# Moving the differential-attention sub-norm gain from the token-major heads to the transposed evacuation in the tail

A Trainium2 kernel in raw Bass, reviewed for correctness before it was run.

## The reference

~~~python
import math
import jax
import jax.numpy as jnp
from jax import lax
import numpy as np
D_MODEL = 1024
BATCH = 1
SEQ = 1024
DEPTH = 1
DEC_BATCH = 8
DEC_SEQ = 1
PAST_LEN = 1024
PAGE_SIZE = 128
HEAD_DIM = 64
NSA_HEADS = 8
CMP_BLOCK = 32
SEL_BLOCK = 64
TOP_N = 16
WINDOW = 512
DIFF_HEADS = 4
DIFF_KV_HEADS = 2
DIFF_GROUP = DIFF_HEADS // DIFF_KV_HEADS
DIFF_VDIM = 2 * HEAD_DIM
NSA_WIDTH = NSA_HEADS * HEAD_DIM
DIFF_WIDTH = DIFF_HEADS * DIFF_VDIM
D_FF = ((8 * D_MODEL + 3 * 256 - 1) // (3 * 256)) * 256
Q_BLOCK = 128
CACHE_SIZES = (HEAD_DIM, HEAD_DIM, HEAD_DIM, HEAD_DIM, DIFF_KV_HEADS * 2 * HEAD_DIM, DIFF_KV_HEADS * DIFF_VDIM)
CACHE_W = sum(CACHE_SIZES)
WIN_W = 2 * HEAD_DIM
IN_SIZES = (NSA_WIDTH, CACHE_W, WIN_W, 3 * NSA_HEADS, DIFF_HEADS * 2 * HEAD_DIM, 2 * D_MODEL)
IN_W = sum(IN_SIZES)
FORCE_SCORE = 1e9
NEG_INF = -1e30
EPS = 1e-6
kernel_name = 'nsa_diffattn_gated_merge_step'
def _offsets(sizes):
    out, acc = [], 0
    for s in sizes[:-1]:
        acc += s
        out.append(acc)
    return out
def _w_buf():
    return min(WINDOW, PAST_LEN)
def _rms(x, g):
    xf = x.astype(jnp.float32)
    y = xf * lax.rsqrt(jnp.mean(xf * xf, axis=-1, keepdims=True) + EPS)
    return (y * g.astype(jnp.float32)).astype(x.dtype)
def _alibi(n):
    return 2.0 ** (-8.0 * jnp.arange(1, n + 1, dtype=jnp.float32) / n)
def _masked_softmax(s, mask):
    s = jnp.where(mask, s, NEG_INF)
    m = jnp.max(s, axis=-1, keepdims=True)
    e = jnp.where(mask, jnp.exp(s - m), 0.0)
    return e / jnp.maximum(jnp.sum(e, axis=-1, keepdims=True), 1e-30)
def _sdpa(q, k, v, dist, mask, slopes):
    s = jnp.einsum('...qhd,...kd->...hqk', q, k, preferred_element_type=jnp.float32) * (HEAD_DIM ** -0.5)
    s = s - slopes[:, None, None] * dist.astype(jnp.float32)[..., None, :, :]
    p = _masked_softmax(s, mask[..., None, :, :])
    o = jnp.einsum('...hqk,...kv->...qhv', p.astype(v.dtype), v)
    return o, p
def _map_query_blocks(fn, q_pos, q):
    B, T = q.shape[:2]
    qb = min(Q_BLOCK, T)
    nb = -(-T // qb)
    pad = nb * qb - T
    pos_b = jnp.pad(q_pos, (0, pad), mode='edge').reshape(nb, qb)
    q_b = jnp.pad(q, [(0, 0), (0, pad)] + [(0, 0)] * (q.ndim - 2))
    q_b = jnp.moveaxis(q_b.reshape(B, nb, qb, *q.shape[2:]), 1, 0)
    out = lax.map(lambda args: fn(*args), (pos_b, q_b))
    out = jnp.moveaxis(out, 0, 1)
    return out.reshape(B, nb * qb, *out.shape[3:])[:, :T]
def _append(past, new, total):
    parts = [new] if past is None else [past, new]
    k = sum(p.shape[1] for p in parts)
    if total > k:
        parts.append(jnp.zeros((new.shape[0], total - k, new.shape[2]), new.dtype))
    return jnp.concatenate(parts, axis=1) if len(parts) > 1 else parts[0]
def _window_banded(q, k, v, slopes):
    B, T, H, D = q.shape
    qb = min(Q_BLOCK, T)
    nb = T // qb
    span = qb + WINDOW
    kp = jnp.pad(k, ((0, 0), (WINDOW, 0), (0, 0)))
    vp = jnp.pad(v, ((0, 0), (WINDOW, 0), (0, 0)))
    idx = jnp.arange(nb)[:, None] * qb + jnp.arange(span)[None, :]
    kpos = idx - WINDOW
    qpos = jnp.arange(T).reshape(nb, qb)
    dist = qpos[:, :, None] - kpos[:, None, :]
    mask = (dist >= 0) & (dist < WINDOW) & (kpos[:, None, :] >= 0)
    o, _ = _sdpa(q.reshape(B, nb, qb, H, D), kp[:, idx], vp[:, idx], dist, mask, slopes)
    return o.reshape(B, T, H, v.shape[-1])
def _layer(x, c, past_parts, past_win, pos0, lam_init, w):
    B, T, _ = x.shape
    f32 = jnp.float32
    mod = jnp.einsum('bd,de->be', jax.nn.silu(c), w['w_ada']) + w['b_ada']
    sh1, sc1, ga1, sh2, sc2, ga2 = jnp.split(mod[:, None, :], 6, axis=-1)
    h = _rms(x, w['norm1_g']) * (1.0 + sc1) + sh1
    z = h @ w['w_in']
    q_nsa, kv_new, win_new, nsa_gl, q_dif, merge_l = jnp.split(z, _offsets(IN_SIZES), axis=-1)
    q_pos = pos0 + jnp.arange(T)
    new_parts = jnp.split(kv_new, _offsets(CACHE_SIZES), axis=-1)
    pasts = [None] * len(CACHE_SIZES) if past_parts is None else past_parts
    K = T + (0 if past_parts is None else past_parts[0].shape[1])
    k_pos = jnp.arange(K)
    slopes_a = _alibi(NSA_HEADS)
    knorm = w['nsa_k_norm']
    qn = _rms(q_nsa.reshape(B, T, NSA_HEADS, HEAD_DIM), w['nsa_q_norm'])
    Kp = -(-K // SEL_BLOCK) * SEL_BLOCK
    ck, cv, sk, sv = [_append(p, n, Kp) for p, n in zip(pasts[:4], new_parts[:4])]
    n_cmp, n_sel = Kp // CMP_BLOCK, Kp // SEL_BLOCK
    n_top = min(TOP_N, n_sel)
    kc = jnp.einsum('bnld,l->bnd', ck.reshape(B, n_cmp, CMP_BLOCK, HEAD_DIM) + w['nsa_cmp_pe'], w['nsa_cmp_wk'])
    vc = jnp.einsum('bnld,l->bnd', cv.reshape(B, n_cmp, CMP_BLOCK, HEAD_DIM), w['nsa_cmp_wv'])
    kc = _rms(kc, knorm[0])
    cmp_end = jnp.arange(n_cmp) * CMP_BLOCK + (CMP_BLOCK - 1)
    ks = _rms(sk, knorm[1]).reshape(B, n_sel, SEL_BLOCK, HEAD_DIM)
    vs = sv.reshape(B, n_sel, SEL_BLOCK, HEAD_DIM)
    blk = jnp.arange(n_sel)
    def nsa_block(qp, qb):
        nq = qp.shape[0]
        dist_c = qp[:, None] - cmp_end[None, :]
        o_c, p_c = _sdpa(qb, kc, vc, dist_c, dist_c >= 0, slopes_a)
        imp = p_c.sum(axis=1).reshape(B, nq, n_sel, SEL_BLOCK // CMP_BLOCK).sum(-1)
        forced = (blk[None, :] == (qp // SEL_BLOCK)[:, None]) | (blk[None, :] == 0)
        score = jnp.where(forced, FORCE_SCORE, imp)
        score = jnp.where(blk[None, :] * SEL_BLOCK <= qp[:, None], score, -1.0)
        _, idx = lax.top_k(score, n_top)
        kg = jax.vmap(lambda a, i: a[i])(ks, idx).reshape(B, nq, n_top * SEL_BLOCK, HEAD_DIM)
        vg = jax.vmap(lambda a, i: a[i])(vs, idx).reshape(B, nq, n_top * SEL_BLOCK, HEAD_DIM)
        pos_g = (idx[..., None] * SEL_BLOCK + jnp.arange(SEL_BLOCK)).reshape(B, nq, n_top * SEL_BLOCK)
        dist_s = (qp[None, :, None] - pos_g)[:, :, None, :]
        o_s, _ = _sdpa(qb[:, :, None], kg, vg, dist_s, dist_s >= 0, slopes_a)
        return jnp.stack([o_c, o_s[:, :, 0]], axis=-2)
    o_cs = _map_query_blocks(nsa_block, q_pos, qn)
    w_buf = _w_buf() if past_win is None else past_win.shape[1]
    base = jnp.zeros((B, w_buf, WIN_W), x.dtype) if past_win is None else past_win
    win_all = jnp.concatenate([base, win_new], axis=1)
    win_state = win_all[:, -w_buf:]
    kw, vw = jnp.split(win_all, 2, axis=-1)
    kw = _rms(kw, knorm[2])
    if past_win is None:
        o_w = _window_banded(qn, kw[:, w_buf:], vw[:, w_buf:], slopes_a)
    else:
        wpos = pos0 - w_buf + jnp.arange(w_buf + T)
        dist_w = q_pos[:, None] - wpos[None, :]
        mask_w = (dist_w >= 0) & (dist_w < WINDOW) & (wpos[None, :] >= 0)
        o_w, _ = _sdpa(qn, kw, vw, dist_w, mask_w, slopes_a)
    g = jax.nn.sigmoid(nsa_gl.reshape(B, T, NSA_HEADS, 3, 1))
    o_a = g[..., 0, :] * o_cs[..., 0, :] + g[..., 1, :] * o_cs[..., 1, :] + g[..., 2, :] * o_w
    y_a = o_a.reshape(B, T, NSA_WIDTH) @ w['w_br_nsa']
    slopes_b = _alibi(DIFF_HEADS).reshape(DIFF_KV_HEADS, DIFF_GROUP)
    dk, dv = [_append(p, n, K) for p, n in zip(pasts[4:], new_parts[4:])]
    qd = _rms(q_dif.reshape(B, T, DIFF_KV_HEADS, DIFF_GROUP, 2, HEAD_DIM), w['diff_q_norm'])
    kd = _rms(dk.reshape(B, K, DIFF_KV_HEADS, 2, HEAD_DIM), w['diff_k_norm'])
    vd = dv.reshape(B, K, DIFF_KV_HEADS, DIFF_VDIM)
    lq1, lk1, lq2, lk2 = [w['diff_lambda'][i].astype(f32) for i in range(4)]
    lam = jnp.exp(jnp.sum(lq1 * lk1)) - jnp.exp(jnp.sum(lq2 * lk2)) + lam_init
    def diff_block(qp, qb):
        dist = qp[:, None] - k_pos[None, :]
        s = jnp.einsum('bqngmd,bknmd->bngmqk', qb, kd, preferred_element_type=f32) * (HEAD_DIM ** -0.5)
        s = s - slopes_b[:, :, None, None, None] * dist.astype(f32)
        p = _masked_softmax(s, dist >= 0)
        a = p[:, :, :, 0] - lam * p[:, :, :, 1]
        return jnp.einsum('bngqk,bknv->bqngv', a.astype(vd.dtype), vd)
    o_b = _map_query_blocks(diff_block, q_pos, qd)
    o_b = _rms(o_b, w['diff_subln']) * (1.0 - lam_init)
    y_b = o_b.reshape(B, T, DIFF_WIDTH) @ w['w_br_diff']
    g_a, g_b = jnp.split(jax.nn.sigmoid(merge_l), 2, axis=-1)
    x = x + ga1 * ((g_a * y_a + g_b * y_b) @ w['w_out'])
    h2 = _rms(x, w['norm2_g']) * (1.0 + sc2) + sh2
    u_gate, u_val = jnp.split(h2 @ w['w_ffn_in'], 2, axis=-1)
    x = x + ga2 * ((jax.nn.silu(u_gate) * u_val) @ w['w_ffn_out'])
    return x, kv_new, win_state
def setup_inputs(seed: int = 0) -> dict:
    key = jax.random.key(seed)
    ks = jax.random.split(key, 26)
    f32 = jnp.float32
    n_pages = PAST_LEN // PAGE_SIZE
    n_used = DEC_BATCH * n_pages
    n_phys = n_used + n_used // 4
    w_buf = min(WINDOW, PAST_LEN)
    L = DEPTH
    def nrm(k, shape, scale):
        return scale * jax.random.normal(k, shape, f32)
    def gain(k, shape):
        return 1.0 + 0.05 * jax.random.normal(k, shape, f32)
    page_table = jax.random.permutation(ks[4], n_phys)[:n_used].reshape(DEC_BATCH, n_pages).astype(jnp.int32)
    return {
        'x_prompt': nrm(ks[0], (BATCH, SEQ, D_MODEL), 1.0),
        'x_sample': nrm(ks[1], (DEC_BATCH, DEC_SEQ, D_MODEL), 1.0),
        'cache_kv': nrm(ks[2], (L, n_phys, PAGE_SIZE, CACHE_W), 1.0),
        'state_win_kv': nrm(ks[3], (L, DEC_BATCH, w_buf, WIN_W), 1.0),
        'page_table': page_table,
        'c_prompt': nrm(ks[5], (BATCH, D_MODEL), 1.0),
        'c_sample': nrm(ks[6], (DEC_BATCH, D_MODEL), 1.0),
        'w_ada': nrm(ks[7], (L, D_MODEL, 6 * D_MODEL), 0.5 * D_MODEL ** -0.5),
        'b_ada': nrm(ks[8], (L, 6 * D_MODEL), 0.05),
        'norm1_g': gain(ks[9], (L, D_MODEL)),
        'norm2_g': gain(ks[10], (L, D_MODEL)),
        'w_in': nrm(ks[11], (L, D_MODEL, IN_W), D_MODEL ** -0.5),
        'nsa_q_norm': gain(ks[12], (L, HEAD_DIM)),
        'nsa_k_norm': gain(ks[13], (L, 3, HEAD_DIM)),
        'nsa_cmp_wk': (1.0 + 0.1 * jax.random.normal(ks[14], (L, CMP_BLOCK), f32)) / CMP_BLOCK,
        'nsa_cmp_wv': (1.0 + 0.1 * jax.random.normal(ks[15], (L, CMP_BLOCK), f32)) / CMP_BLOCK,
        'nsa_cmp_pe': nrm(ks[16], (L, CMP_BLOCK, HEAD_DIM), 0.1),
        'diff_q_norm': gain(ks[17], (L, HEAD_DIM)),
        'diff_k_norm': gain(ks[18], (L, HEAD_DIM)),
        'diff_lambda': nrm(ks[19], (L, 4, HEAD_DIM), 0.1),
        'diff_subln': gain(ks[20], (L, DIFF_VDIM)),
        'w_br_nsa': nrm(ks[21], (L, NSA_WIDTH, D_MODEL), NSA_WIDTH ** -0.5),
        'w_br_diff': nrm(ks[22], (L, DIFF_WIDTH, D_MODEL), DIFF_WIDTH ** -0.5),
        'w_out': nrm(ks[23], (L, D_MODEL, D_MODEL), D_MODEL ** -0.5),
        'w_ffn_in': nrm(ks[24], (L, D_MODEL, 2 * D_FF), D_MODEL ** -0.5),
        'w_ffn_out': nrm(ks[25], (L, D_FF, D_MODEL), D_FF ** -0.5),
    }
def reference(x_prompt, x_sample, cache_kv, state_win_kv, page_table, c_prompt, c_sample,
              w_ada, b_ada, norm1_g, norm2_g, w_in, nsa_q_norm, nsa_k_norm, nsa_cmp_wk, nsa_cmp_wv,
              nsa_cmp_pe, diff_q_norm, diff_k_norm, diff_lambda, diff_subln, w_br_nsa, w_br_diff,
              w_out, w_ffn_in, w_ffn_out):
    n_pages = page_table.shape[1]
    past_len = n_pages * PAGE_SIZE
    dec_b = x_sample.shape[0]
    bounds = [0] + _offsets(CACHE_SIZES) + [CACHE_W]
    xp, xs = x_prompt, x_sample
    kv_p, kv_s, win_p, win_s = [], [], [], []
    for l in range(DEPTH):
        w = {
            'w_ada': w_ada[l], 'b_ada': b_ada[l], 'norm1_g': norm1_g[l], 'norm2_g': norm2_g[l],
            'w_in': w_in[l], 'nsa_q_norm': nsa_q_norm[l], 'nsa_k_norm': nsa_k_norm[l],
            'nsa_cmp_wk': nsa_cmp_wk[l], 'nsa_cmp_wv': nsa_cmp_wv[l], 'nsa_cmp_pe': nsa_cmp_pe[l],
            'diff_q_norm': diff_q_norm[l], 'diff_k_norm': diff_k_norm[l], 'diff_lambda': diff_lambda[l],
            'diff_subln': diff_subln[l], 'w_br_nsa': w_br_nsa[l], 'w_br_diff': w_br_diff[l],
            'w_out': w_out[l], 'w_ffn_in': w_ffn_in[l], 'w_ffn_out': w_ffn_out[l],
        }
        lam_init = 0.8 - 0.6 * math.exp(-0.3 * l)
        past_parts = [cache_kv[l, page_table, :, a:b].reshape(dec_b, past_len, b - a)
                      for a, b in zip(bounds[:-1], bounds[1:])]
        xp, kvp, wp = _layer(xp, c_prompt, None, None, 0, lam_init, w)
        xs, kvs, ws = _layer(xs, c_sample, past_parts, state_win_kv[l], past_len, lam_init, w)
        kv_p.append(kvp)
        kv_s.append(kvs)
        win_p.append(wp)
        win_s.append(ws)
    return (xp, xs, jnp.stack(kv_p), jnp.stack(kv_s), jnp.stack(win_p), jnp.stack(win_s))
_drawn_inputs = setup_inputs
def setup_inputs(seed=0):
    import zlib
    import numpy as np
    out = dict(_drawn_inputs(seed))
    spreads = {}
    factors = {'norm2_g': 3.795,
     'nsa_q_norm': 8.0,
     'nsa_k_norm': 8.0,
     'nsa_cmp_wk': 8.0,
     'nsa_cmp_wv': 52.611,
     'nsa_cmp_pe': 8.0,
     'diff_q_norm': 8.0,
     'diff_k_norm': 8.0,
     'diff_lambda': 4.974,
     'diff_subln': 7.887}
    for name, (base, spread) in spreads.items():
        noise = np.random.default_rng([zlib.crc32(name.encode()), seed]).standard_normal(out[name].shape)
        drawn = base * np.exp(spread * noise) if base else spread * noise
        out[name] = jnp.asarray(drawn.astype(out[name].dtype))
    for name, factor in factors.items():
        out[name] = (out[name] * factor).astype(out[name].dtype)
    return out
~~~

## The kernel before

This version passed the check below.

Parts that the change does not touch are left out, as marked.

~~~python
from contextlib import ExitStack
import numpy as np
from collections import namedtuple
import concourse.bass as bass
from concourse import mybir
F32 = mybir.dt.float32
F32R = mybir.dt.float32r
I32 = mybir.dt.int32
ALU = mybir.AluOpType
ACT = mybir.ActivationFunctionType
AX = mybir.AxisListType
ds = bass.ds
P = 128
D = 1024
KD = D // P
SEQ = 1024
TT = SEQ // P
NDEC = 8
NTOK = SEQ + NDEC
NC9 = NDEC + 1
HD = 64
NH = 8
NDH = 4
WINDOW = 512
PAST = 1024
PAGE = 128
NPAGE = PAST // PAGE
D_FF = 2816
EPS = 1e-6
NEG = -1e30
LAM_INIT = 0.8 - 0.6 * 1.0
C_QN, C_CK, C_CV, C_SK, C_SV, C_DK, C_DV, C_WK, C_WV, C_G, C_QD, C_M = np.cumsum(
    [0, 512, 64, 64, 64, 64, 256, 256, 64, 64, 24, 512]).tolist()
ZW = C_M
CACHE_W = 768
ZCH = 324
NZCH = ZW // ZCH
MC = 2 * D
TCH = NTOK // 3
assert ZCH * NZCH == ZW and TCH * 3 == NTOK
class Scope:
# ... lines 42 to 46 left out
    def __exit__(self, *a):
        if self.sems and a[0] is None:
            for x in Scope.cleared:
                self.nc.release_semaphore(x)
# ... lines 51 to 54 left out
    def sb(self, name, shape, dt=F32, side=None):
        return self.stack.enter_context(self.nc.sbuf_tensor(f"{self.tag}_{name}", shape, dt, side=side or self.side))
    def ps(self, name, shape, dt=F32):
        return self.stack.enter_context(self.nc.psum_tensor(f"{self.tag}_{name}", shape, dt))
    def sem(self, name):
        self.sems.append(self.nc.alloc_semaphore(f"{self.tag}_{name}"))
        return self.sems[-1]
    def pool_sem(self, name):
        return self.nc.alloc_semaphore(f"{self.tag}_{name}")
def f32(ap):
    return ap.bitcast(F32)
def modulation_and_h(nc, io, g):
    WC = 256
    NMOD = 6 * D // WC
    ZC = ZW // 8
    NZ = ZW // ZC
    RAWS, SPLITS = 3, 3
# ... lines 72 to 307 left out
Z_AHEAD = 4
Z_ORDER = [4, 5, 0, 1, 2, 3]
def project_token_major(nc, io, g, a):
    NM6 = ZW // ZCH
    ORDER = Z_ORDER
# ... lines 313 to 318 left out
    with Scope(nc, "z") as s:
# ... lines 320 to 333 left out
        with nc.Block() as block:
# ... lines 335 to 346 left out
            def _(pool):
# ... lines 348 to 370 left out
                for t in range(TT):
                    q = g.z[:, t, C_QD:C_M].rearrange("p (a b) -> p a b", b=HD)
                    pool.tensor_tensor(q, q, rs[:, t, 14:22].unsqueeze(2).broadcast_to([P, 8, HD]), ALU.mult).then_inc(qp, 1)
                    pool.wait_ge(qp, 2 * t + 1)
                    pool.tensor_tensor(q, q, g.gain[:, 5:6, :].broadcast_to([P, 8, HD]), ALU.mult).then_inc(qp, 1)
            @block.scalar
            def _(act):
                for u, (n, t) in enumerate(units):
                    c = ORDER[n]
                    act.wait_ge(acc_full, u + 1)
                    act.activation(g.z[:, t, c * ZCH:(c + 1) * ZCH], acc[u % 6][:, 0:ZCH], ACT.Copy).then_inc(z_done, 1)
                    if n in closing:
                        i = turns[n, t]
# ... lines 384 to 397 left out
            def _(dve):
# ... lines 399 to 403 left out
                def split(n):
# ... lines 405 to 411 left out
                    dve.wait_ge(w_hi, n)
                    dve.tensor_tensor(wlo[j], raw, f32(whi[j]), ALU.subtract).then_inc(w_lo, 1)
                    dve.wait_ge(w_lo, n)
                    dve.sem_inc(raw_free, 1)
# ... lines 416 to 462 left out
NORMS = [(C_QN, NH, 0), (C_SK, 1, 8), (C_DK, 4, 9), (C_WK, 1, 13), (C_QD, 8, 14)]
NG = 22
KEY_PAIRS = [((C_SK, 8, 1), (C_WK, 13, 2)), ((C_DK, 9), (C_DK + HD, 10)), ((C_DK + 2 * HD, 11), (C_DK + 3 * HD, 12))]
# ... lines 466 to 469 left out
def prepare_keys(nc, io, g, a):
# ... lines 471 to 475 left out
    with Scope(nc, "keys") as s:
# ... lines 477 to 489 left out
        with nc.Block() as block:
            @block.scalar
            def _(act):
# ... lines 493 to 496 left out
                for i in range(6):
                    own = upper[i % 2]
                    act.wait_ge(kt, i // 2 + 1)
                    act.activation(g.kk[i][own, :], pk[i // 2 % 2][own, :], ACT.Copy).then_inc(khi, 1)
            @block.tensor
            def _(pe):
# ... lines 503 to 518 left out
            def low(dve, i):
                own, other = upper[i % 2], upper[1 - i % 2]
                dve.wait_ge(khi, i + 1)
                dve.tensor_tensor(g.kk[i][other, :], pk[i // 2 % 2][own, :], f32(g.kk[i][own, :]), ALU.subtract).then_inc(klo, 1)
            @block.vector
            def _(dve):
                dve.tensor_tensor(ckp[:], g.z[:, 0:TT, C_CK:C_CV], g.pe4[:].unsqueeze(1).broadcast_to([P, TT, HD]), ALU.add).then_inc(cp, 1)
                dve.memset(g.vcb[:], 0.0).then_inc(qs, 1)
                for x, (c, slot, gain) in enumerate(KEY_PAIRS[0]):
                    dve.tensor_tensor(kn[0][:, :, x, :], g.z[:, 0:TT, c:c + HD],
                                      rs[:, 0:TT, slot:slot + 1].broadcast_to([P, TT, HD]), ALU.mult).then_inc(scaled, 1)
                for x, (c, slot, gain) in enumerate(KEY_PAIRS[0]):
                    dve.wait_ge(scaled, x + 1)
                    dve.tensor_tensor(kn[0][:, :, x, :], kn[0][:, :, x, :],
                                      g.gain[:, gain + 1, :].unsqueeze(1).broadcast_to([P, TT, HD]), ALU.mult).then_inc(scaled, 1)
                dve.wait_ge(scaled, 4)
                dve.sem_inc(k_ready, 1)
                def diff_keys(i):
# ... lines 537 to 539 left out
                    dve.tensor_tensor(kn[i % 2][:], g.z[:, 0:TT, c:c + 2 * HD].rearrange("p t (x d) -> p t x d", x=2),
                                      rs[:, 0:TT, slot:slot + 2].unsqueeze(3).broadcast_to([P, TT, 2, HD]), ALU.mult).then_inc(k_ready, 1)
                diff_keys(1)
                dve.wait_ge(qs, 1)
# ... lines 544 to 561 left out
                dve.wait_ge(cs, 7)
                dve.tensor_tensor(g.kkc[HD:P, :], pkc[HD:P, :], f32(g.kkc[HD:P, :]), ALU.subtract).then_inc(cs, 1)
                for i in range(2, 6):
                    low(dve, i)
# ... lines 566 to 568 left out
def attention_stream():
    TILES = [0, 7, 1, 6, 2, 5, 3, 4]
    C_AT, T_AT, V_AT, Q_AT = 14, 2, 3, 8
    LEAD = 58
# ... lines 573 to 609 left out
def attention(nc, io, g):
    items, jobs = attention_stream()
    NU = 2 * TT
    NJ = len(jobs)
    LAG = 4
    RING = 6
    HALF = SEQ // 2
# ... lines 617 to 628 left out
    VCOL = (C_SV, C_WV)
    CHAIN = [job_of[False, TT * (NDH - 1) - 1] + LAG + 3, job_of[False, TT * NDH - 1] + LAG + 3]
    BANK, BANKS = 512, 4
# ... lines 632 to 643 left out
    with Scope(nc, "nsa") as s:
# ... lines 645 to 679 left out
        NC = 8
# ... lines 681 to 683 left out
        with nc.Block() as block:
# ... lines 685 to 687 left out
            @block.gpsimd
            def _(pool):
                def sparse_queries(h):
                    if h:
                        pool.wait_ge(q_ps, 2 * h)
                    for d in range(2):
                        pool.tensor_copy(qd[:, :, d, :], g.z[:, 0:TT, C_QN + h * HD:C_QN + (h + 1) * HD]).then_inc(q_dup, 1)
                def two_queries(j):
                    if j:
                        pool.wait_ge(q2_ps, 4 * j)
                    for m in range(2):
                        for d in range(2):
                            c = C_QD + (2 * j + m) * HD
                            pool.tensor_copy(q2d[:, :, m, d, :], g.z[:, 0:TT, c:c + HD]).then_inc(q2_dup, 1)
                def normalise_head(j):
                    o = g.z[:, :, C_QD + j * 2 * HD:C_QD + (j + 1) * 2 * HD]
                    pool.wait_ge(o_inv, 1 if j < NDH - 1 else 2)
                    pool.tensor_tensor(o, o, oss[:, :, j:j + 1].broadcast_to([P, TT, 2 * HD]), ALU.mult).then_inc(o_norm, 1)
                    pool.wait_ge(o_norm, 2 * j + 1)
                    pool.tensor_tensor(o, o, g.subln[:].unsqueeze(1).broadcast_to([P, TT, 2 * HD]), ALU.mult).then_inc(o_norm, 1)
                sparse_queries(0)
                two_queries(0)
                for kind, x in items:
                    if kind == "queries" and x[1] == 1 and x[0] + 1 < NH:
                        sparse_queries(x[0] + 1)
                    if kind == "two queries" and x[1] == 1 and x[0] % 2 == 1 and x[0] // 2 + 1 < NDH:
                        two_queries(x[0] // 2 + 1)
                for j in range(NDH):
                    normalise_head(j)
            @block.tensor
            def _(pe):
                def score(c0, q, i, k0, k1, keys):
                    for a, b in key_chunks(k1 - k0):
                        for n in range(2):
                            mm = pe.matmul(sc[:, c0 + a:c0 + b], q[n][:, i * P:(i + 1) * P], keys[:, k0 + a:k0 + b],
                                           start=(n == 0), stop=(n == 1))
                    return mm
                def transpose_probs(t):
# ... lines 726 to 823 left out
            def _(act):
                def evacuate(t):
# ... lines 826 to 829 left out
                    act.activation(probT[t % 2][:, 0:n, :].rearrange("p a b -> p (a b)"), tp[0][:, 0:n * P],
                                   ACT.Copy).then_inc(tp_act, 1)
                def finish_two(t):
                    j, i = jobs[t].head, jobs[t].tile
                    o = out[jobs[t].group % 2][:, 0, :]
                    act.wait_ge(pv_done, t + 1)
                    act.activation(g.z[:, i, j * 2 * HD + C_QD:(j + 1) * 2 * HD + C_QD], o, ACT.Copy, scale=share2[:, i, 0:1]).then_inc(d_step, 1)
                    act.activation(junk[jobs[t].at % 2][:], o, ACT.Square, scale=share2[:, i, 0:1],
                                   accum_out=oss[:, i, j:j + 1]).then_inc(d_free, 1)
                def exponential(n, pr, negmax, sums):
                    act.wait_ge(biased, smallest[n] + 1)
                    act.activation(pr, pr, ACT.Exp, bias=negmax, scale=-1.0, accum_out=sums).then_inc(p_full, 1)
                def close(t):
                    v = t - LAG - 2
# ... lines 844 to 849 left out
                for n, (kind, x) in enumerate(items):
                    if kind == "queries":
                        h, half = x
                        act.wait_ge(q_ps, 2 * h + half + 1)
                        act.activation(qhi[h % 2][:, half * HALF:(half + 1) * HALF], sc[:, start[n]:start[n] + HALF], ACT.Copy).then_inc(q_hi, 1)
                    if kind == "two queries":
                        y, half = x
                        act.wait_ge(q2_ps, 2 * y + half + 1)
                        act.activation(q2hi[y % 2][:, half * HALF:(half + 1) * HALF], sc[:, start[n]:start[n] + HALF], ACT.Copy).then_inc(q2_hi, 1)
                    if kind == "unit":
                        jb = jobs[x]
# ... lines 861 to 883 left out
            def _(dve):
# ... lines 885 to 908 left out
                def compressed(h, at):
# ... lines 910 to 913 left out
                    if at == 0:
                        step(dve.tensor_reduce(cm[:], scmp[:], AX.X, ALU.max), 1)
                        dve.tensor_tensor(scmp[:], scmp[:], all32(cm), ALU.subtract).then_inc(c_step, 1)
                    if at == 1:
                        dve.wait_ge(c_exp, h + 1)
# ... lines 919 to 967 left out
                for n, (kind, x) in enumerate(items):
                    at_sc = sc[:, start[n]:]
                    if kind == "queries":
                        h, half = x
                        part = slice(half * HALF, (half + 1) * HALF)
                        dve.wait_ge(q_hi, 2 * h + half + 1)
                        dve.tensor_tensor(qlo[h % 2][:, part], at_sc[:, 0:HALF], f32(qhi[h % 2][:, part]), ALU.subtract).then_inc(q_lo, 1)
                    if kind == "two queries":
                        y, half = x
                        part = slice(half * HALF, (half + 1) * HALF)
                        dve.wait_ge(q2_hi, 2 * y + half + 1)
                        dve.tensor_tensor(q2lo[y % 2][:, part], at_sc[:, 0:HALF], f32(q2hi[y % 2][:, part]), ALU.subtract).then_inc(q2_lo, 1)
                    if kind == "compressed":
                        dve.tensor_scalar(g.tcmp[:], g.tcmp[:], 0.5, None, ALU.mult).then_inc(tab_c, 1)
# ... lines 982 to 1025 left out
T_CMP, T_SN, T_S, T_FIRST, T_MAP, T_IDX, T_SUM, T_END = np.cumsum(
# ... lines 1027 to 1039 left out
def tail(nc, io, g):
    KB = NH * HD // P
    NU = 4 * KB + 1
    NF = D_FF // P
    NO = 3 * KD
    LASTP = SEQ - 2 * TCH
    with Scope(nc, "tail") as s:
# ... lines 1047 to 1110 left out
        MERGED = KD + 2
        NORM_AT = {3: (0, 1, 2), 4: (3, 4, 5), 5: (6, 7)}
        BR_ALL = 6 * KD
        def oT(u):
            if u < NU - 1:
                half = slice(u // KD * 512, u // KD * 512 + 512)
# ... lines 1117 to 1121 left out
        with nc.Block() as block:
            @block.sync
            def _(sp):
                with sp.Fori(0, KD // 2) as i:
                    for j in range(2):
                        n = i * 2 + j
                        sp.wait_ge(raw_free, n + 1)
                        sp.dma_start(raw[j][:, 0:KB, :], w_a[:, :, ds(n * P, P)]).then_inc(w_in[j], 16)
                        sp.dma_start(raw[j][:, KB:2 * KB, :], w_b[:, :, ds(n * P, P)]).then_inc(w_in[j], 16)
                        sp.wait_ge(gate_free, n + 1)
                        sp.dma_start(gate[j], gate_v[ds(n * P, P), :, :]).then_inc(gate_in[j], 16)
# ... lines 1133 to 1156 left out
                pool.wait_ge(m_split, MERGED)
                for t in range(4, 6):
                    pool.dma_start(xt[t], x_v[:, t, :]).then_inc(x_in[t], 16)
                for t in range(6, 8):
                    pool.wait_ge(xT_sb, 2 * (t - 6) + 2)
                    pool.dma_start(xt[t], x_v[:, t, :]).then_inc(x_in[t], 16)
                pool.wait_ge(xT_sb, 6)
                pool.dma_start(xst, io["x_sample"].rearrange("b t d -> (b t) d")).then_inc(x_in[TT], 16)
            def act_merge(act):
                def hi_branch(n, j, round):
                    act.wait_ge(w_in[j], round * 32 + 32)
                    act.wait_ge(w_free, n + 1)
                    act.activation(whi[j], raw[j], ACT.Copy).then_inc(w_hi, 1)
                def hi_merged(n, j):
                    act.wait_ge(merged, n + 1)
                    act.activation(channel(m_hi, n), gate[j][:, 0, :], ACT.Copy).then_inc(m_hi_done, 1)
                for u in range(NU):
                    act.wait_ge(oT_ps, u + 1)
                    act.activation(oT(u)[1], oT(u)[0], ACT.Copy).then_inc(oT_hi_done, 1)
                    if u == 3:
                        hi_branch(0, 0, 0)
                act.wait_ge(oT_split, NU)
                hi_branch(1, 1, 0)
                with act.Fori(0, KD // 2 - 1) as i:
                    for j in range(2):
                        hi_branch(i * 2 + j + 2, j, i + 1)
                        hi_merged(i * 2 + j, j)
                hi_merged(KD - 2, 0)
            def act_output(act):
                def hi_output_weights(n):
                    act.wait_ge(wo_in[n % 2], n // 2 * 16 + 16)
                    act.activation(wo_hi[n], wo_raw[n % 2], ACT.Copy).then_inc(wo_hi_done, 1)
                def x_evacuated(v):
                    t, half = v // 2, v % 2
                    act.wait_ge(xT_ps, v + 1)
                    if v < 2 * TT:
                        act.activation(x2T[:, half * 4:half * 4 + 4, t * P:(t + 1) * P], b_x[v % 2].rearrange("p (k t) -> p k t", k=4),
                                       ACT.Copy).then_inc(xT_sb, 1)
                    else:
                        act.activation(x2T[:, :, SEQ:NTOK], b_x[v % 2][:, 0:KD * NDEC].rearrange("p (k t) -> p k t", k=KD),
                                       ACT.Copy).then_inc(xT_sb, 1)
                def square(u):
                    c, n = u // KD, u % KD
# ... lines 1200 to 1244 left out
            def hi_hidden(act, f, j):
                act.wait_ge(u_in[j], (f - j) * 16 + 32)
                act.activation(uhi[j], raw_u[j], ACT.Copy).then_inc(u_hi_done, 1)
            def silu(act, f, j, c):
                n = f * 3 + c
# ... lines 1250 to 1252 left out
            def act_ffn(act):
                def hi_output(f, j):
                    act.wait_ge(o_in[j], (f - j) * 8 + 16)
                    act.activation(ohi[j], raw_o[j], ACT.Copy).then_inc(o_hi_done, 1)
                def silus(f, j):
                    silu(act, f, j, 0)
# ... lines 1259 to 1272 left out
                for t in range(TT + 1):
                    act.wait_ge(y_ps, 2 * t + 1)
                    if t >= 4:
                        act.wait_ge(y_out[t % 4], t // 4 * 16)
                    act.activation(y[t % 4][0:rows(t), 0:512], pg[t % 2][0:rows(t), :], ACT.Copy).then_inc(y_sb[0], 1)
            @block.scalar
            def _(act):
# ... lines 1280 to 1282 left out
            def pe_merge(pe):
                def turned(u):
                    if u >= 6:
                        pe.wait_ge(oT_split, u - 5)
                    if u < NU - 1:
                        col = cols[u % KD]
# ... lines 1289 to 1299 left out
                                           start=(k == b * KB and q == 0), stop=(k == (b + 1) * KB - 1 and q == 2))
                    mm.then_inc(br_full, 1)
                def products(n, j, first):
                    for c in range(first, 3):
                        pe.wait_ge(prod, n * 6 + c * 2 + 2)
                        for b in range(2):
                            branch(j, c, b)
                for u in range(13):
                    turned(u)
                pe.wait_ge(oT_split, KD)
                pe.wait_ge(w_lo, 1)
                pe.wait_ge(prod, 2)
                branch(0, 0, 0)
                for u in range(13, 15):
                    turned(u)
                branch(0, 0, 1)
                for u in range(15, NU):
                    turned(u)
                pe.wait_ge(oT_split, NU)
                products(0, 0, 1)
                pe.wait_ge(w_lo, 2)
                products(1, 1, 0)
                with pe.Fori(0, KD // 2 - 1) as i:
                    for j in range(2):
                        n = i * 2 + j + 2
                        pe.wait_ge(w_lo, n + 1)
                        products(n, j, 0)
            def squares_summed(pe, c):
                pe.wait_ge(added, (c + 1) * (KD - 1))
                if c == 0:
                    pe.wait_ge(prod, 6 + BR_ALL - 1)
                else:
                    pe.wait_ge(mean, c)
                pe.matmul(b_ss, ones[:], part[c % 2], start=True, stop=True).then_inc(ss_ps, 1)
            def pe_output(pe):
                def x_transposed(v):
                    t, half = v // 2, v % 2
# ... lines 1337 to 1433 left out
            def dve_merge(dve):
                def lo_branch(n, j):
                    dve.wait_ge(w_hi, n + 1)
                    dve.tensor_tensor(wlo[j], raw[j], f32(whi[j]), ALU.subtract).then_inc(w_lo, 1)
                    dve.wait_ge(w_lo, n + 1)
                    dve.sem_inc(raw_free, 1)
# ... lines 1440 to 1443 left out
                def merge(n, j, round):
# ... lines 1445 to 1452 left out
                    dve.wait_ge(m_hi_done, n + 1)
                    dve.tensor_tensor(channel(m_lo, n), gate[j][:, 0, :], f32(channel(m_hi, n)), ALU.subtract).then_inc(m_split, 1)
                    dve.wait_ge(m_split, n + 1)
                    dve.sem_inc(gate_free, 1)
                def merge_last(n, j):
                    dve.wait_ge(gate_in[j], n // 2 * 16 + 16)
                    for c in range(3):
# ... lines 1460 to 1463 left out
                        dve.tensor_tensor(first, first, second, ALU.add).then_inc(merged, 1)
                        dve.wait_ge(merged, n + 1 + c)
                        dve.tensor_copy(both, first).then_inc(m_hi_done, 1)
                        dve.wait_ge(m_hi_done, n + 1 + c)
                        dve.tensor_tensor(m_lo[:, n, tok(c)], first, f32(both), ALU.subtract).then_inc(m_split, 1)
                        if c == 0:
                            lo_output_weights(dve, 0)
                dve.sem_inc(raw_free, 2)
                dve.sem_inc(gate_free, 2)
                dve.sem_inc(prod, 6)
                dve.sem_inc(w_free, 2)
                dve.memset(ones[:], 1.0).then_inc(coef, 1)
                dve.scalar_tensor_tensor(out=aT[:], in0=g.modT[:, 4 * KD:5 * KD, :], scalar=1.0,
                                         in1=g.gT[:, KD:2 * KD].unsqueeze(2).broadcast_to([P, KD, NC9]), op0=ALU.add, op1=ALU.mult).then_inc(coef, 1)
                dve.memset(total_s[:], 0.0).then_inc(tot0, 1)
                for u in range(NU):
                    src, hi, lo = oT(u)
                    dve.wait_ge(oT_hi_done, u + 1)
                    dve.tensor_tensor(lo, src, f32(hi), ALU.subtract).then_inc(oT_split, 1)
                    if u == 6:
                        lo_branch(0, 0)
                with dve.Fori(0, KD // 2 - 1) as i:
                    merge(i * 2, 0, i)
                    merge(i * 2 + 1, 1, i)
                merge(KD - 2, 0, KD // 2 - 1)
                merge_last(KD - 1, 1)
            def lo_output_weights(dve, n):
                dve.wait_ge(wo_hi_done, n + 1)
                dve.tensor_tensor(wo_lo[n], wo_raw[n % 2], f32(wo_hi[n]), ALU.subtract).then_inc(wo_split, 1)
            def split_hidden(dve, f, j):
                dve.wait_ge(u_hi_done, f + 1)
                dve.tensor_tensor(ulo[j], raw_u[j], f32(uhi[j]), ALU.subtract).then_inc(u_ready, 1)
                dve.wait_ge(u_ready, f + 1)
                dve.sem_inc(raw_u_free, 1)
            def activated(dve, f, j, c):
                n, b = f * 3 + c, (j + c) % 2
                dve.wait_ge(silu_done, n + 1)
                dve.wait_ge(val_full, n + 1)
                dve.tensor_tensor(av[b], pv[b][:, 0:TCH], sg[b], ALU.mult).then_inc(a_done, 1)
            def dve_output(dve):
# ... lines 1504 to 1537 left out
                def lo_h(c, k):
# ... lines 1539 to 1541 left out
                    dve.scalar_tensor_tensor(out=h_lo[:, k, here], in0=t_n[v % 2][:, 0:part_w(c)], scalar=g.modT[:, 3 * KD + k, NDEC:NC9],
                                             in1=f32(h_hi[:, k, here]), op0=ALU.add, op1=ALU.subtract).then_inc(h_ready, 1)
                def normalised(c, ks):
                    for i in range(0, len(ks), 2):
# ... lines 1546 to 1549 left out
                def decode_h():
# ... lines 1551 to 1559 left out
                    dve.wait_ge(hs_st, 4)
                    dve.tensor_tensor(h_lo[:, :, late], hs[:], f32(h_hi[:, :, late]), ALU.subtract).then_inc(hs_st, 1)
                dve.wait_ge(coef, 2)
                for n in range(KD):
# ... lines 1564 to 1601 left out
            def dve_ffn(dve):
                def split_output(f, j):
                    dve.wait_ge(o_hi_done, f + 1)
                    dve.tensor_tensor(olo[j], raw_o[j], f32(ohi[j]), ALU.subtract).then_inc(o_ready, 1)
                    dve.wait_ge(o_ready, f + 1)
                    dve.sem_inc(raw_o_free, 1)
                def gated(f, j, before=None):
                    for c in range(3):
# ... lines 1610 to 1617 left out
                        dve.wait_ge(a_hi_done, n + 1)
                        dve.tensor_tensor(a_lo[j][:, tok(c)], av[b], f32(a_hi[j][:, tok(c)]), ALU.subtract).then_inc(a_ready, 1)
                        if before is not None:
                            accumulate(before, 2 * c + 1)
# ... lines 1622 to 1655 left out
                    accumulate(NF - 1, p)
                dve.wait_ge(o_read, NF * NO + 4)
                dve.tensor_tensor(total_s[:], total_s[:], g.modT[:, 5 * KD:6 * KD, 0:NDEC], ALU.mult).then_inc(fin_s, 1)
                dve.wait_ge(fin_s, 1)
                late = x2T[:, :, SEQ:NTOK]
                dve.tensor_tensor(late, late, total_s[:], ALU.add).then_inc(fin_s, 1)
                for t in range(2, TT + 1):
                    returned(t)
            @block.vector
            def _(dve):
                dve_merge(dve)
                dve_output(dve)
                dve_ffn(dve)
def load_constants(act, io, g):
    gains = [io["nsa_q_norm"][0:1, :]] + [io["nsa_k_norm"][0, i:i + 1, :] for i in range(3)] + \
        [io["diff_k_norm"][0:1, :], io["diff_q_norm"][0:1, :]]
    for i, gn in enumerate(gains):
        act.dma_start(g.gain[:, i, :], gn.broadcast_to([P, HD])).then_inc(g.loads, 16)
    act.dma_start(g.subln[:], io["diff_subln"][0:1, :].broadcast_to([P, 2 * HD])).then_inc(g.loads, 16)
    act.dma_start(g.lamb[:].rearrange("p a b -> p (a b)"),
                  io["diff_lambda"].rearrange("l a b -> l (a b)").broadcast_to([P, 4 * HD])).then_inc(g.loads, 16)
    for q in range(4):
        quarter = slice(32 * q, 32 * q + 32)
        act.dma_start(g.pe4[quarter, :], io["nsa_cmp_pe"][0]).then_inc(g.loads, 16)
        act.dma_start(g.wcol[quarter, 0:1], io["nsa_cmp_wk"].rearrange("l c -> c l")).then_inc(g.loads, 16)
        act.dma_start(g.wcol[quarter, 1:2], io["nsa_cmp_wv"].rearrange("l c -> c l")).then_inc(g.loads, 16)
def gates_and_decode(nc, io, g):
    NM = MC // P
    NP = NDEC // 2
    R = 16
    NW = WINDOW // P
    NY = 11
    NK = NPAGE + 1
    HALVES = NM * 3 * 2
    OFF, STEP = 8, 21
    S_SEL, S_DIF, S_WIN, S_END = 0, NK * R, 2 * NK * R, 2 * NK * R + (NW + 1) * R
    KW = 512
    with Scope(nc, "dec") as s:
# ... lines 1694 to 1779 left out
        NLOAD = 20
        zrow = lambda c, k: g.zd[:, c:c + k * HD].rearrange("p (a b) -> p a b", b=HD)
        sel3 = lambda a, n: a.rearrange("p (t x h) -> p t x h", t=n, x=2)
        with nc.Block() as block:
            @block.sync
            def _(sp):
                sp.dma_start(ptab[:], io["page_table"].rearrange("b n -> (b n)").unsqueeze(0)).then_inc(pt_in, 16)
                sp.dma_start(tab[:], io["dec_tab"]).then_inc(t_in, 16)
                sp.dma_start(io["new_d"], g.zd[:, C_CK:C_G]).then_inc(row_d, 16)
# ... lines 1789 to 1841 left out
            def _(pool):
# ... lines 1843 to 1864 left out
                pool.affine_select(out=pos[:, 1, 0:NW + 1], in_=pos[:, 1, 0:NW + 1], compare_op=ALU.is_ge, fill=NEG, base=-1, pattern=[[P, NW + 1]],
                                   channel_multiplier=1).then_inc(cst, 1)
                pool.wait_ge(g.loads, NLOAD * 16)
                for v in range(2):
                    w4 = g.wcmp[:, v, 28:32]
# ... lines 1870 to 1914 left out
            def _(act):
# ... lines 1916 to 1937 left out
                for H in range(HALVES):
                    if H % 2 == 0 and H:
                        gates(H // 2 - 1)
                    for p in range(NP):
# ... lines 1942 to 1949 left out
                        if 1 <= h < 1 + NY:
                            at = p * NY + h - 1
                            act.wait_ge(kt_full, at + 1)
                            if at >= 3:
                                act.wait_ge(kt_used, at - 2)
                            act.activation(kT[at % 3][:], kt[at % 2][:], ACT.Copy).then_inc(kt_sb, 1)
                        if h == 1:
                            act.wait_ge(means, 2 * p + 2)
# ... lines 1958 to 1962 left out
                        if h == 7:
                            act.wait_ge(sC_max, p + 1)
                            act.activation(pC[:], pC[:], ACT.Exp, bias=st[:, 0:1], scale=1.0, accum_out=st[:, 4:5]).then_inc(sC_exp, 1)
                        if h == 16:
                            act.wait_ge(shifted, p + 1)
# ... lines 1968 to 1971 left out
                act.wait_ge(means, 2 * NP + 2)
                act.activation(nr[:, 0:NDH], nr[:, 0:NDH], ACT.Sqrt).then_inc(roots, 1)
            @block.tensor
            def _(pe):
# ... lines 1976 to 2146 left out
            def _(dve):
# ... lines 2148 to 2152 left out
                def split(n):
# ... lines 2154 to 2161 left out
                    dve.wait_ge(w_hi, n + 1)
                    dve.tensor_tensor(wlo[j][:], raw[j][:], f32(whi[j][:]), ALU.subtract).then_inc(w_lo, 1)
                    dve.wait_ge(w_lo, n + 1)
                    dve.sem_inc(raw_free, 1)
                def constants():
                    dve.wait_ge(g.loads, NLOAD * 16)
                    for i in (0, 5):
                        dve.tensor_scalar(g.gain[:, i, :], g.gain[:, i, :], HD ** -0.5, None, ALU.mult).then_inc(lam, 1)
# ... lines 2170 to 2172 left out
                    dve.tensor_reduce(lsum[:], lprod, AX.X, ALU.add).then_inc(lam, 1)
                    dve.tensor_scalar(g.subln[:], g.subln[:], 1.0 - LAM_INIT, None, ALU.mult).then_inc(lam, 1)
                    dve.wait_ge(lexp, 1)
                    dve.tensor_tensor(g.neglam[:], lsum[:, 1:2], lsum[:, 0:1], ALU.subtract).then_inc(lam, 1)
                    dve.wait_ge(lam, 6)
                    dve.tensor_scalar(g.neglam[:], g.neglam[:], -LAM_INIT, None, ALU.add).then_inc(lam, 1)
# ... lines 2179 to 2281 left out
                def scaled_scores(p):
# ... lines 2283 to 2295 left out
                    if p == 0:
                        dve.wait_ge(tabs, 2 * NH + 2 * NDH)
                    link(dve.tensor_tensor(sco[:], sco[:], bias[:], ALU.add))
                    dve.wait_ge(mask_ps, p + 1)
# ... lines 2300 to 2380 left out
                for H in range(HALVES):
# ... lines 2382 to 2389 left out
                    if H == HALVES - 6:
                        dve.wait_ge(z_in, 16)
                        dve.tensor_copy(zhi, zraw).then_inc(z_hi, 1)
                        dve.wait_ge(z_hi, 1)
                        dve.tensor_tensor(zlo, zraw, f32(zhi), ALU.subtract).then_inc(z_lo, 1)
                outputs(NP - 1)
                dve.wait_ge(od_in, 16)
                qo = g.zdo[:, 0:512].rearrange("p (a b) -> p a b", b=HD)
                for b, gt in enumerate((1, 2, 0)):
                    gb = g.G8[:, gt:24:3].unsqueeze(2).broadcast_to([NDEC, NH, HD])
                    part = od[:, :, b * HD:(b + 1) * HD]
                    if b == 0:
                        dve.wait_ge(gat, 1)
                        link(dve.tensor_tensor(qo, part, gb, ALU.mult))
                    else:
                        link(dve.tensor_tensor(part, part, gb, ALU.mult))
                        link(dve.tensor_tensor(qo, qo, part, ALU.add))
                do = g.zdo[:, 512:1024].rearrange("p (j v) -> p j v", j=NDH)
                for nn in range(2):
                    ins = dve.tensor_tensor(do[:, 2 * nn:2 * nn + 2, :], od[:, 4 * nn:4 * nn + 2, 3 * HD:5 * HD], od[:, 4 * nn + 2:4 * nn + 4, 3 * HD:5 * HD], ALU.add)
                link(ins)
                link(dve.tensor_tensor(osq, do, do, ALU.mult))
                link(dve.tensor_reduce(nr[:, 0:NDH], osq, AX.X, ALU.add))
                dve.tensor_scalar(nr[:, 0:NDH], nr[:, 0:NDH], 1.0 / (2 * HD), EPS, ALU.mult, ALU.add).then_inc(means, 1)
                dve.wait_ge(roots, 2 * NP + 2)
                link(dve.reciprocal(nr[:, 0:NDH], nr[:, 0:NDH]))
                link(dve.tensor_tensor(do, do, nr[:, 0:NDH].unsqueeze(2).broadcast_to([NDEC, NDH, 2 * HD]), ALU.mult))
                link(dve.tensor_tensor(do, do, g.subln[0:NDEC].unsqueeze(1).broadcast_to([NDEC, NDH, 2 * HD]), ALU.mult))
class Globals:
    pass
def trunk_step(nc, io):
    g = Globals()
    Scope.cleared = []
    with Scope(nc, "g") as s:
        g.ident = s.sb("ident", [P, P])
        g.modT = s.sb("modT", [P, 6 * KD, NC9])
        g.gT = s.sb("gT", [P, 16])
        g.const_ready = s.sem("const_ready")
        g.loads = s.sem("loads")
        with nc.Block() as block:
            @block.gpsimd
            def _(pool):
                pool.memset(g.ident[:], 0.0).then_inc(g.const_ready, 1)
                pool.wait_ge(g.const_ready, 1)
                pool.affine_select(out=g.ident[:], in_=g.ident[:], compare_op=ALU.not_equal, fill=1.0, base=0,
                                   pattern=[[-1, P]], channel_multiplier=1).then_inc(g.const_ready, 1)
        h = Scope(nc, "h")
        g.hT_hi = h.sb("hT_hi", [P, KD, NTOK], F32R)
        g.hT_lo = h.sb("hT_lo", [P, KD, NTOK], F32R)
        c = Scope(nc, "c", side="right")
        g.zdo = c.sb("zdo", [NDEC, 2 * NH * HD])
        g.gain = c.sb("gain", [P, 6, HD])
        g.subln = c.sb("subln", [P, 2 * HD])
        g.neglam = c.sb("neglam", [P, 1])
        g.wcmp = c.sb("wcmp", [P, 2, 60])
        g.pe4 = c.sb("pe4", [P, HD])
        g.lamb = c.sb("lamb", [P, 4, HD])
        g.wcol = c.sb("wcol", [P, 2])
        g.G8 = c.sb("G8", [NDEC, 24])
        with Scope(nc, "dz", side="right") as dz:
            g.zd = dz.sb("zd", [NDEC, ZW])
            g.graw0 = dz.sb("graw0", [P, KD, P])
            g.graw_in = h.sem("graw_in")
            modulation_and_h(nc, io, g)
            with Scope(nc, "kin") as kin:
                g.kin = kin.sb("kin", [P, 2, NPAGE, 512])
            g.zraw = h.sb("zraw", [P, KD, ZCH])
            g.zhi, g.zlo = (h.sb(x, [P, KD, ZCH], F32R) for x in ("zhi", "zlo"))
            h.sb("pad", [P, 2 * NPAGE * 512 - 3 * KD * ZCH])
            g.z_next = h.sem("z_next")
            g.z_banks = [h.ps(f"bank{i}", [P, 512]) for i in range(Z_AHEAD)]
# ... lines 2461 to 2499 left out
_OUTS = [("y_p", (1, SEQ, D)), ("y_s", (NDEC, 1, D)), ("kv_p", (1, 1, SEQ, CACHE_W)),
         ("kv_s", (1, NDEC, 1, CACHE_W)), ("win_p", (1, 1, WINDOW, 128)), ("win_s", (1, NDEC, WINDOW, 128))]
_SCRATCH = [("mod_d", (NC9, 6 * D)), ("gate_d", (MC, NTOK)), ("x2_d", (SEQ, D)), ("x2s_d", (NDEC, D)), ("new_d", (NDEC, C_G - C_CK)), ("dec_d", (NDEC * 8, 5 * HD))]
def kernel(**inputs):
# ... lines 2504 to 2508 left out
    for name, a in inputs.items():
        a = _np.ascontiguousarray(a)
        arrays[f"in_{name}"] = a
        io[name] = nc.dram_tensor(f"in_{name}", a.shape, mybir.dt.from_np(a.dtype), kind="ExternalInput").ap()
    arrays["in_dec_tab"] = decode_table()
    io["dec_tab"] = nc.dram_tensor("in_dec_tab", (16, T_END), F32, kind="ExternalInput").ap()
    for name, shape in _OUTS:
        io[name] = nc.dram_tensor(f"out_{name}", shape, F32, kind="ExternalOutput").ap()
    for name, shape in _SCRATCH:
        io[name] = nc.dram_tensor(name, shape, F32).ap()
# ... lines 2519 to 2522 left out
~~~

## The change

The sub-norm gain of the differential heads becomes a per-partition column, `g.subln` of shape `[P, 1]`. It is applied while the transposed attention output is split into high and low parts, because one differential head's 128 channels fill one transposed tile. This removes one GPSIMD pass per head over `g.z` and one VectorE multiply in the decode path. The decode unit, which holds both branches, is split in two on ScalarE and VectorE, and the waits on the whole split rise from `NU` to `NU + 1`.

~~~diff
--- before.py
+++ after.py
@@ -702,10 +702,8 @@
                 def normalise_head(j):
                     o = g.z[:, :, C_QD + j * 2 * HD:C_QD + (j + 1) * 2 * HD]
                     pool.wait_ge(o_inv, 1 if j < NDH - 1 else 2)
                     pool.tensor_tensor(o, o, oss[:, :, j:j + 1].broadcast_to([P, TT, 2 * HD]), ALU.mult).then_inc(o_norm, 1)
-                    pool.wait_ge(o_norm, 2 * j + 1)
-                    pool.tensor_tensor(o, o, g.subln[:].unsqueeze(1).broadcast_to([P, TT, 2 * HD]), ALU.mult).then_inc(o_norm, 1)
                 sparse_queries(0)
                 two_queries(0)
                 for kind, x in items:
                     if kind == "queries" and x[1] == 1 and x[0] + 1 < NH:
@@ -1171,12 +1169,19 @@
                     act.wait_ge(merged, n + 1)
                     act.activation(channel(m_hi, n), gate[j][:, 0, :], ACT.Copy).then_inc(m_hi_done, 1)
                 for u in range(NU):
                     act.wait_ge(oT_ps, u + 1)
-                    act.activation(oT(u)[1], oT(u)[0], ACT.Copy).then_inc(oT_hi_done, 1)
+                    src, hi, lo = oT(u)
+                    if u == NU - 1:
+                        act.activation(hi[:, 0:KB], src[:, 0:KB], ACT.Copy).then_inc(oT_hi_done, 1)
+                        act.activation(hi[:, KB:2 * KB], src[:, KB:2 * KB], ACT.Copy, scale=g.subln[:]).then_inc(oT_hi_done, 1)
+                    elif u % KD >= KB:
+                        act.activation(hi, src, ACT.Copy, scale=g.subln[:]).then_inc(oT_hi_done, 1)
+                    else:
+                        act.activation(hi, src, ACT.Copy).then_inc(oT_hi_done, 1)
                     if u == 3:
                         hi_branch(0, 0, 0)
-                act.wait_ge(oT_split, NU)
+                act.wait_ge(oT_split, NU + 1)
                 hi_branch(1, 1, 0)
                 with act.Fori(0, KD // 2 - 1) as i:
                     for j in range(2):
                         hi_branch(i * 2 + j + 2, j, i + 1)
@@ -1314,9 +1319,9 @@
                     turned(u)
                 branch(0, 0, 1)
                 for u in range(15, NU):
                     turned(u)
-                pe.wait_ge(oT_split, NU)
+                pe.wait_ge(oT_split, NU + 1)
                 products(0, 0, 1)
                 pe.wait_ge(w_lo, 2)
                 products(1, 1, 0)
                 with pe.Fori(0, KD // 2 - 1) as i:
@@ -1478,9 +1483,18 @@
                 dve.memset(total_s[:], 0.0).then_inc(tot0, 1)
                 for u in range(NU):
                     src, hi, lo = oT(u)
                     dve.wait_ge(oT_hi_done, u + 1)
-                    dve.tensor_tensor(lo, src, f32(hi), ALU.subtract).then_inc(oT_split, 1)
+                    if u == NU - 1:
+                        dve.tensor_tensor(lo[:, 0:KB], src[:, 0:KB], f32(hi[:, 0:KB]), ALU.subtract).then_inc(oT_split, 1)
+                        dve.wait_ge(oT_hi_done, NU + 1)
+                        dve.scalar_tensor_tensor(out=lo[:, KB:2 * KB], in0=src[:, KB:2 * KB], scalar=g.subln[:], in1=f32(hi[:, KB:2 * KB]),
+                                                 op0=ALU.mult, op1=ALU.subtract).then_inc(oT_split, 1)
+                    elif u % KD >= KB:
+                        dve.scalar_tensor_tensor(out=lo, in0=src, scalar=g.subln[:], in1=f32(hi),
+                                                 op0=ALU.mult, op1=ALU.subtract).then_inc(oT_split, 1)
+                    else:
+                        dve.tensor_tensor(lo, src, f32(hi), ALU.subtract).then_inc(oT_split, 1)
                     if u == 6:
                         lo_branch(0, 0)
                 with dve.Fori(0, KD // 2 - 1) as i:
                     merge(i * 2, 0, i)
@@ -1670,9 +1684,9 @@
     gains = [io["nsa_q_norm"][0:1, :]] + [io["nsa_k_norm"][0, i:i + 1, :] for i in range(3)] + \
         [io["diff_k_norm"][0:1, :], io["diff_q_norm"][0:1, :]]
     for i, gn in enumerate(gains):
         act.dma_start(g.gain[:, i, :], gn.broadcast_to([P, HD])).then_inc(g.loads, 16)
-    act.dma_start(g.subln[:], io["diff_subln"][0:1, :].broadcast_to([P, 2 * HD])).then_inc(g.loads, 16)
+    act.dma_start(g.subln[:], io["diff_subln"].rearrange("l c -> c l")).then_inc(g.loads, 16)
     act.dma_start(g.lamb[:].rearrange("p a b -> p (a b)"),
                   io["diff_lambda"].rearrange("l a b -> l (a b)").broadcast_to([P, 4 * HD])).then_inc(g.loads, 16)
     for q in range(4):
         quarter = slice(32 * q, 32 * q + 32)
@@ -2413,9 +2427,8 @@
                 dve.tensor_scalar(nr[:, 0:NDH], nr[:, 0:NDH], 1.0 / (2 * HD), EPS, ALU.mult, ALU.add).then_inc(means, 1)
                 dve.wait_ge(roots, 2 * NP + 2)
                 link(dve.reciprocal(nr[:, 0:NDH], nr[:, 0:NDH]))
                 link(dve.tensor_tensor(do, do, nr[:, 0:NDH].unsqueeze(2).broadcast_to([NDEC, NDH, 2 * HD]), ALU.mult))
-                link(dve.tensor_tensor(do, do, g.subln[0:NDEC].unsqueeze(1).broadcast_to([NDEC, NDH, 2 * HD]), ALU.mult))
 class Globals:
     pass
 def trunk_step(nc, io):
     g = Globals()
@@ -2438,9 +2451,9 @@
         g.hT_lo = h.sb("hT_lo", [P, KD, NTOK], F32R)
         c = Scope(nc, "c", side="right")
         g.zdo = c.sb("zdo", [NDEC, 2 * NH * HD])
         g.gain = c.sb("gain", [P, 6, HD])
-        g.subln = c.sb("subln", [P, 2 * HD])
+        g.subln = c.sb("subln", [P, 1])
         g.neglam = c.sb("neglam", [P, 1])
         g.wcmp = c.sb("wcmp", [P, 2, 60])
         g.pe4 = c.sb("pe4", [P, HD])
         g.lamb = c.sb("lamb", [P, 4, HD])
~~~

## The check

The check is the build for the chip, then a run in the instruction-level simulator with its race detector on. The run must end, and the outputs must be finite and agree with the reference within bounds. The ways it can end:

A. it passes
B. a data race: two accesses to the same memory (SBUF, PSUM or DRAM) that nothing orders, a PSUM bank conflict among them
C. a semaphore race: a wait that different increments can meet, or an increment or clear that is not ordered with a wait and can change what the wait sees
D. deadlock or hang: instructions wait on each other for ever, whether the build finds the cycle, the simulator stops, or the run times out
E. NaN or inf turns up in an output or on the way
F. wrong values: finite, but they differ from the reference by more than the check allows
G. a read of memory that was never written or still holds another tile's data, or an access out of bounds
H. the build refuses the kernel: no space, an operand or instruction that the hardware rules do not allow, or a check of the builder such as low-precision accumulation
I. the chip stops the program with an error

## The review, before the run

**Layout and indices.** `KB = 4`, `KD = 8`, `NU = 17`. Units 0 to 15 are two token halves of eight channel tiles. Tiles 4 to 7 should be the differential heads, as `u % KD >= KB` assumes. One head is 128 channels, so partition p is channel p and a `[P, 1]` gain is right. In `g.zdo`, columns 512 to 1023 hold the same heads, so `KB:2 * KB` is right if the last `oT(u)` is `[P, KD, NDEC]`. That line is not shown.

**The constant.** `io["diff_subln"].rearrange("l c -> c l")` gives 128 by 1, the form already used for `nsa_cmp_wk`. The load count stays 20. `tensor_scalar(g.subln[:], ..., 1.0 - LAM_INIT, ...)` still applies 0.8. `g.subln` shares scope `c` with `g.zdo`, the source of the decode unit, so it should be live in the tail. It is written blocks earlier.

**Numerics.** ScalarE rounds `src * gain` into the F32R high part. VectorE forms `src * gain - hi`. The gain commutes with the per-token inverse norm. `ACT.Copy` with a pointer scale is already used with `share2`. `scalar_tensor_tensor` with a pointer scalar is already used for `h_lo`. VectorE has one PSUM tensor input. Safe.

**Semaphore counts.**
- `oT_hi_done` gets 16 + 2 = 18, all from ScalarE in order. VectorE waits u + 1, then 18.
- `oT_split` gets 18, all from VectorE in order. `pe.wait_ge(oT_split, NU + 1)` and the ScalarE wait can both be met.
- `turned(u)` waits at most 11, inside the units that increment once, so ring reuse is unchanged.
- `o_norm` falls from 8 to 4. Its only visible waiter was deleted, and Pool's visible body has no other.
- The removed decode `link` was the last in its chain.

No cycle appears. `hi_branch(0, 0, 0)` still precedes `lo_branch(0, 0)`.

**SBUF in the last unit.** ScalarE writes `hi[:, KB:2 * KB]` while VectorE may read `hi[:, 0:KB]`. The bytes are disjoint.

**PSUM in the last unit: least trust.** Previously ScalarE made one read of each unit's bank and VectorE waited for it. While VectorE read unit u, ScalarE was on the next of six banks. `turned` kept the PE off the bank until the split.

Now ScalarE makes two reads of the last unit. `act.activation(hi[:, 0:KB], src[:, 0:KB], ACT.Copy)` raises `oT_hi_done` to 17. `act.activation(hi[:, KB:2 * KB], src[:, KB:2 * KB], ...)` follows and raises it to 18. VectorE's `dve.wait_ge(oT_hi_done, u + 1)` with u = 16 passes at 17, and it then reads `src[:, 0:KB]`. The wait for `NU + 1` comes only after that subtraction.

So ScalarE's second read and VectorE's first are unordered. The unit is 8 × 8 = 64 fp32 columns, 256 bytes, almost surely inside one 2 KiB bank. Both reads span all 128 partitions. ScalarE takes columns 32 to 63 and VectorE columns 0 to 31, so no byte is shared, but the bank and all four quadrants are.

The Trainium skill's PSUM page says two engines on one bank and quadrant collide even when both only read and the columns are disjoint. Elsewhere the kernel avoids this. In `prepare_keys`, ScalarE and VectorE may share a bank, but on different partition halves. Waiting for `NU + 1` before the first VectorE read would order the pair.

The remaining doubt is whether the detector counts two reads as a bank conflict. If it does not, the rest looks sound.

Chances: A 0.30, B 0.58, C 0.02, D 0.03, E 0.01, F 0.02, G 0.01, H 0.02, I 0.01.

Forecast: B

## The result

The version failed with a data race.

~~~text
PsumBankConflict: PSUM bank conflict (core 0): DVE READ(tail_bank) and the earlier Activation READ(tail_bank) both use PSUM bank 6, partitions 0-31, and nothing orders them: the earlier instruction is Activation instruction #829 and engine DVE is only synchronized with Activation instructions through #828. Two engines may not access one 2048-byte PSUM bank within the same 32-partition quadrant at the same time, reads included and whether or not their bytes overlap (here partitions 0-127 on Activation and 0-127 on DVE): the bank is one single-ported RAM per partition and the hardware does not arbitrate. On trn2 the NEFF runs to completion and NRT reports TRAINIUM_NC_ERROR_TYPE_PSUM_COLLISION (NRT_EXEC_COMPLETED_WITH_ERR, code 1004), a colliding read can return corrupted data and a colliding Activation or DVE write is mostly dropped; measured for every pairing of a PE write, an Activation read or write and a DVE read or write in one block, clean across quadrants and across banks. Order the two with a semaphore wait, or put them on different banks. (neuron-cc's scheduler fences such pairs, in a pass concourse does not run; Tile serializes the accesses to each PSUM bank.)
Prior Instruction I-15034 : ACT Activation out=[dt.float32r@l1_oT_hi_set+5152:[[8256, 128], [1032, 4], [1, 8]]] in=[dt.float32@tail_bank_set+3104:[[4096, 128], [1, 32]], 0, dt.float32@c_subln_set:[[1, 128], [1, 1]], 0] func=ActivationFunctionType.Copy  update:S[tail_oT_hi_done]++1
Current Instruction I-17809 : DVE TensorTensor wait:S[tail_oT_hi_done]>=17 out=[dt.float32r@l1_oT_lo_set+1024:[[8256, 128], [1032, 4], [1, 8]]] in=[dt.float32@tail_bank_set+3072:[[4096, 128], [1, 32]], dt.float32@l1_oT_hi_set+1024:[[8256, 128], [1032, 4], [1, 8]]] op=AluOpType.subtract  update:S[tail_oT_split]++1
~~~

## The repair

A later version passed the same check. Against the failing version:

~~~diff
--- before.py
+++ after.py
@@ -1479,20 +1479,20 @@
                 dve.sem_inc(w_free, 2)
                 dve.memset(ones[:], 1.0).then_inc(coef, 1)
                 dve.scalar_tensor_tensor(out=aT[:], in0=g.modT[:, 4 * KD:5 * KD, :], scalar=1.0,
                                          in1=g.gT[:, KD:2 * KD].unsqueeze(2).broadcast_to([P, KD, NC9]), op0=ALU.add, op1=ALU.mult).then_inc(coef, 1)
                 dve.memset(total_s[:], 0.0).then_inc(tot0, 1)
                 for u in range(NU):
                     src, hi, lo = oT(u)
                     dve.wait_ge(oT_hi_done, u + 1)
                     if u == NU - 1:
+                        dve.wait_ge(oT_hi_done, NU + 1)
                         dve.tensor_tensor(lo[:, 0:KB], src[:, 0:KB], f32(hi[:, 0:KB]), ALU.subtract).then_inc(oT_split, 1)
-                        dve.wait_ge(oT_hi_done, NU + 1)
                         dve.scalar_tensor_tensor(out=lo[:, KB:2 * KB], in0=src[:, KB:2 * KB], scalar=g.subln[:], in1=f32(hi[:, KB:2 * KB]),
                                                  op0=ALU.mult, op1=ALU.subtract).then_inc(oT_split, 1)
                     elif u % KD >= KB:
                         dve.scalar_tensor_tensor(out=lo, in0=src, scalar=g.subln[:], in1=f32(hi),
                                                  op0=ALU.mult, op1=ALU.subtract).then_inc(oT_split, 1)
                     else:
                         dve.tensor_tensor(lo, src, f32(hi), ALU.subtract).then_inc(oT_split, 1)
                     if u == 6:
                         lo_branch(0, 0)
~~~

## Why

The fault is the split of the decode unit's evacuation, u = NU - 1 = 16, into two ScalarE instructions, with VectorE still released after the first one.

ScalarE's order for that unit is:
1. `act.activation(hi[:, 0:KB], src[:, 0:KB], ACT.Copy)`, which raises `oT_hi_done` from 16 to 17.
2. `act.activation(hi[:, KB:2 * KB], src[:, KB:2 * KB], ACT.Copy, scale=g.subln[:])`, which raises it to 18.

VectorE's order is `dve.wait_ge(oT_hi_done, u + 1)`, a wait for 17, then `dve.tensor_tensor(lo[:, 0:KB], src[:, 0:KB], f32(hi[:, 0:KB]), ALU.subtract)`. Only after that comes `dve.wait_ge(oT_hi_done, NU + 1)`, the wait for 18. The value 17 proves that ScalarE's first read is finished and says nothing of its second. Nothing else orders that second read against VectorE's first.

The message fits number for number. VectorE is synchronised through Activation #828, the first half, and the conflicting instruction is #829, the second half. ScalarE reads `tail_bank_set+3104` and VectorE `tail_bank_set+3072`, each 32 fp32 columns. A partition's row is 4096 fp32 and a bank 512, so 3072 is the start of bank 6 and 3104 lies 32 columns into it. No byte is shared, but both reads use bank 6 on partitions 0-127. The message names quadrant 0-31.

Before the change, each unit had one ScalarE read. The wait for `u + 1` therefore meant that ScalarE had finished with the unit's PSUM. The split broke that meaning for one unit only. The byte dependency was in fact guarded correctly: VectorE read `hi[:, 0:KB]` only after ScalarE wrote it. The unguarded resource was the bank.

The repair moves one line. `dve.wait_ge(oT_hi_done, NU + 1)` now stands before the first subtraction, so both ScalarE reads complete before VectorE touches the bank. This is a cure: the two accesses are ordered by a wait on the completion of the second ScalarE read. The wait for 17 in front of it becomes redundant, and the second VectorE instruction is still covered by the moved wait.

The repair adds no cycle. ScalarE issues both halves after `act.wait_ge(oT_ps, u + 1)` with no wait between them, and its wait for the whole split, `act.wait_ge(oT_split, NU + 1)`, comes after both.

Everything else in the change is kept in the repaired version, which passed: the `[P, 1]` load of `diff_subln`, the pointer scale on units with `u % KD >= KB`, the waits on `oT_split` raised to `NU + 1`, the deleted `o_norm` step, and the deleted decode multiply. None of these caused the failure.

The evidence does not show whether the outputs of the failing version would have been wrong in the simulator. It also does not show how long the two reads would overlap on hardware. Putting the two halves of the unit in different banks would be another way out (not run).

## On a chip

Yes, if the two reads overlap in time. The Trainium skill's PSUM page measured a ScalarE read against a VectorE read on one bank and quadrant: the hardware does not arbitrate, colliding readers mostly get wrong data (a smaller share of it for smaller footprints), and the run ends with status 1004. If VectorE is already waiting, it is released just as ScalarE goes on to its second half, so the reads can overlap; if it is still busy with unit 15, they may not. Nothing shown measures it for this kernel.

## The review in hindsight

The review was right and named the exact pair. The deciding step was to count `oT_hi_done` by instruction instead of by unit: "VectorE's `dve.wait_ge(oT_hi_done, u + 1)` with u = 16 passes at 17". It then asked what ScalarE was still doing at that value.

It did not stop at "no byte is shared". It worked out 64 columns, 256 bytes, in one bank over all four quadrants, and the tool's offsets 3072 and 3104 in bank 6 confirm this. The remedy it suggested, waiting for `NU + 1` before the first VectorE read, is the line the repair moved.

It left 0.30 on a pass because it doubted that two reads count as a conflict. The rule it cited already included reads against reads, and the run settled that the detector enforces it. The items it closed as safe and that the repaired version keeps unchanged are borne out by its pass. The SBUF overlap in the last unit is not tested there, because the moved wait now orders those two accesses as well.

## What to carry to other kernels

When one PSUM evacuation is split into several instructions, check again what each semaphore value proves: a count that meant "the engine is done with this bank" may now mean "done with the first piece". In PSUM, check the order of ScalarE and VectorE by bank and 32-partition quadrant, not by bytes alone, and include reads against reads. Before the second engine touches a bank and quadrant, check that it waits for every access of the other engine to that bank and quadrant that could still be running, not merely for the piece of data it consumes.
